# A change to a kernel

A Trainium2 kernel in Tile for eight cores. Each change is traced through the code before it is run; then its result is given, and at the end why.

## The inputs

From the reference program:

~~~python
D_MODEL = 2048
BATCH = 1
SEQ = 512
DEPTH = 1
MIX_WIDTH = D_MODEL
CONV_CH = MIX_WIDTH // 2
CONV_GROUPS = 8
CONV_K = 31
GDN_HEAD_DIM = 128
GDN_V_HEADS = (MIX_WIDTH // 2) // GDN_HEAD_DIM
GDN_QK_HEADS = GDN_V_HEADS // 2
GDN_K_WIDTH = GDN_QK_HEADS * GDN_HEAD_DIM
GDN_V_WIDTH = GDN_V_HEADS * GDN_HEAD_DIM
SHORT_CONV_K = 4
CHUNK = 64
D_FF = ((8 * D_MODEL // 3 + 255) // 256) * 256
FFN_CONV_K = 3
EPS = 1e-6
IN_WIDTH = 2 * CONV_CH + 2 * GDN_K_WIDTH + 2 * GDN_V_WIDTH + 2 * GDN_V_HEADS
kernel_name = "hymba_style_conformer_conv_gated_deltanet_convffn"
_drawn_inputs = setup_float32
def setup_float32(seed: int = 0) -> dict:
    key = jax.random.key(0)
    ks = jax.random.split(key, 24)
    L = DEPTH
    def nrm(k, shape, scale):
        return jax.random.normal(k, shape, jnp.float32) * scale
    dt = jnp.exp(jax.random.uniform(ks[10], (L, GDN_V_HEADS), jnp.float32,
                                    np.log(1e-3).astype(np.float32), np.log(1e-1).astype(np.float32)))
    return {
        "x": nrm(ks[0], (BATCH, SEQ, D_MODEL), 1.0),
        "mix_norm_g": 1.0 + nrm(ks[1], (L, D_MODEL), 0.02),
        "w_in": nrm(ks[2], (L, D_MODEL, IN_WIDTH), D_MODEL ** -0.5),
        "conv_dw_w": nrm(ks[3], (L, CONV_K, CONV_CH), CONV_K ** -0.5),
        "conv_dw_b": nrm(ks[4], (L, CONV_CH), 0.02),
        "conv_ln_g": 1.0 + nrm(ks[5], (L, CONV_CH), 0.02),
        "conv_ln_b": nrm(ks[6], (L, CONV_CH), 0.02),
        "conv_pw_w": nrm(ks[7], (L, CONV_CH, CONV_CH), CONV_CH ** -0.5),
        "conv_pw_b": nrm(ks[8], (L, CONV_CH), 0.02),
        "gdn_conv_w": nrm(ks[9], (L, SHORT_CONV_K, 2 * GDN_K_WIDTH + GDN_V_WIDTH), SHORT_CONV_K ** -0.5),
        "gdn_a_log": jnp.log(jax.random.uniform(ks[11], (L, GDN_V_HEADS), jnp.float32, 1.0, 16.0)),
        "gdn_dt_bias": dt + jnp.log(-jnp.expm1(-dt)),
        "gdn_norm_g": 1.0 + nrm(ks[12], (L, GDN_HEAD_DIM), 0.02),
        "w_out": nrm(ks[13], (L, MIX_WIDTH, D_MODEL), MIX_WIDTH ** -0.5),
        "ffn_norm_g": 1.0 + nrm(ks[14], (L, D_MODEL), 0.02),
        "w_up": nrm(ks[15], (L, D_MODEL, 2 * D_FF), D_MODEL ** -0.5),
        "ffn_conv_w": nrm(ks[16], (L, FFN_CONV_K, D_FF), FFN_CONV_K ** -0.5),
        "ffn_conv_b": nrm(ks[17], (L, D_FF), 0.02),
        "w_down": nrm(ks[18], (L, D_FF, D_MODEL), D_FF ** -0.5),
        "final_norm_g": 1.0 + nrm(ks[19], (D_MODEL,), 0.02),
    }
def setup_float32(seed=0):
    import zlib
    import numpy as np
    out = dict(_drawn_inputs(seed))
    spreads = {}
    factors = {'mix_norm_g': 3.407,
     'conv_dw_b': 19.443,
     'conv_ln_g': 44.416,
     'conv_ln_b': 52.816,
     'conv_pw_b': 35.264,
     'gdn_norm_g': 7.378,
     'ffn_norm_g': 11.71,
     'ffn_conv_b': 16.857,
     'final_norm_g': 8.491}
    for name, (base, spread) in spreads.items():
        noise = np.random.default_rng([zlib.crc32(name.encode()), seed]).standard_normal(out[name].shape)
        drawn = base * np.exp(spread * noise) if base else spread * noise
        out[name] = __import__('jax').numpy.asarray(drawn.astype(out[name].dtype))
    for name, factor in factors.items():
        out[name] = (out[name] * factor).astype(out[name].dtype)
    return out
def setup_inputs():
    return {k: jnp.asarray(v).astype(jnp.bfloat16) for k, v in setup_float32(0).items()}
~~~

## The kernel

This version passes the check below. Parts that the changes do not touch are left out, as marked.

~~~python
from concourse import mybir
import concourse.bass as bass
BF = mybir.dt.bfloat16
F32 = mybir.dt.float32
I32 = mybir.dt.int32
ALU = mybir.AluOpType
ACTF = mybir.ActivationFunctionType
GRP = [list(range(8))]
EPS = 1e-6
AX8 = ("core_a", "core_b", "hbm")
def input_shard_spec():
    return {
        "ffn_norm_g": (None, AX8),
        "conv_dw_w": (None, None, AX8),
        "conv_dw_b": (None, AX8),
        "conv_ln_g": (None, AX8),
        "conv_ln_b": (None, AX8),
        "conv_pw_w": (None, None, AX8),
        "conv_pw_b": (None, AX8),
        "w_out": (None, None, AX8),
        "ffn_conv_w": (None, None, AX8),
        "ffn_conv_b": (None, AX8),
        "w_down": (None, AX8, None),
    }
def kernel(tc, ins, outs):
    nc = tc.nc
    out = outs[0]
    PE, DVE, ACT, POOL, SP = nc.tensor, nc.vector, nc.scalar, nc.gpsimd, nc.sync
    with tc.sbuf_pool(name="keep", bufs=1) as kp, tc.psum_pool(name="ps", bufs=1) as pp:
        mix_cm = tc.sbuf_pool(name="mix", bufs=1)
        mp = mix_cm.__enter__()
        def T(shape, dt=BF, name=None, pool=None, tag=None, bufs=None):
            kw = {}
            if tag is not None:
                kw["tag"] = tag
            if bufs is not None:
                kw["bufs"] = bufs
            return (pool or mp).tile(shape, dt, name=name, **kw)
        def PS(shape, dt=F32, name=None, tag="ps", bufs=4):
            return pp.tile(shape, dt, name=name, tag=tag, bufs=bufs)
        def sync_dep(inst, on, why):
            tc.add_manual_dep(inst.ins, on.ins.name, mybir.DependencyInfo(mybir.DependencyClass.Sync, mybir.DependencyReason.DATA),
                              reason=why)
        win = ins["w_in"][0]
        x2 = [T([128, 4, 2, 512], name=f"x{i}", tag=f"x{i}") for i in range(2)]
        xsrc = ins["x"][0].rearrange("(t p) (c d) -> p t c d", p=128, c=4)
        wkq = T([128, 16, 2, 128], name="wkq", tag="w0")
        wba = T([128, 16, 16], name="wba")
        prm1 = T([16, 128], name="prm1")
        prma = T([12, 128], name="prma")
        prmc = T([31, 128], name="prmc")
        prmb = T([5, 128], name="prmb")
        prm3 = T([26, 128], name="prm3")
        alog = T([128, 2, 8], name="alog")
        ii = T([128, 128], I32, name="ii")
        jj = T([128, 128], I32, name="jj")
        epst = T([128, 1], F32, name="epst", pool=kp)
        onesb = T([128, 512], name="onesb", pool=kp)
        gw = ins["gdn_conv_w"][0]
        def xs(t, c):
            return x2[c // 2][:, t, c % 2, :]
        def ld_w(dst, off, rows=slice(0, 2048)):
            return SP.dma_start(out=dst, in_=win[rows, off].rearrange("(k p) c -> p k c", p=128))
        def rsqrt(dst, src, scale):
            n = dst.shape[0]
            ACT.activation(dst, src, ACTF.Ln, scale=scale, bias=epst[0:n])
            ACT.activation(dst, dst, ACTF.Exp, scale=-0.5)
        xg = T([128, 16, 512], name="xg")
        ss = T([128, 4, 4], F32, name="ss")
        with tc.manual_schedule():
            ACT.dma_start(out=prm1[:], in_=ins["mix_norm_g"][0].rearrange("(r c) -> r c", c=128))
            ACT.preload_act_table_set("natural_log_exp_and_others")
            POOL.iota(ii[:], [[1, 128]], base=0, channel_multiplier=0)
            POOL.iota(jj[:], [[0, 128]], base=0, channel_multiplier=1)
            SP.dma_start(out=x2[0][:, :, 0, :], in_=xsrc[:, :, 0, :])
            pid = SP.partition_id()
            hp = pid // 2
            for c in range(4):
                if c:
                    SP.dma_start(out=x2[c // 2][:, :, c % 2, :], in_=xsrc[:, :, c, :])
                rows = slice(c * 512, (c + 1) * 512)
                ld_w(wkq[:, 4 * c:4 * c + 4, 0, :], bass.ds(hp * 128 + 2560, 128), rows)
                ld_w(wkq[:, 4 * c:4 * c + 4, 1, :], bass.ds(hp * 128 + 2048, 128), rows)
            SP.dma_start(out=wba[:], in_=win[:, 5120:5136].rearrange("(k p) c -> p k c", p=128))
            wag = T([128, 16, 2, 128], name="wag", tag="w1")
            ld_w(wag[:, :, 1, :], bass.ds(pid * 128 + 1024, 128))
            ld_w(wag[:, :, 0, :], bass.ds(pid * 128, 128))
            pidg = POOL.partition_id()
            hpg = pidg // 2
            POOL.dma_start(out=prma[0:4, :], in_=gw[:, bass.ds(hpg * 128 + 512, 128)])
            POOL.dma_start(out=prma[4:8, :], in_=gw[:, bass.ds(hpg * 128, 128)])
            POOL.dma_start(out=prma[8:12, :], in_=gw[:, bass.ds(pidg * 128 + 1024, 128)])
            POOL.dma_start(out=prmc[:], in_=ins["conv_dw_w"][0])
            POOL.dma_start(out=alog[:, 0, :], in_=ins["gdn_a_log"][:, :].to_broadcast([128, 8]))
            POOL.dma_start(out=alog[:, 1, :], in_=ins["gdn_dt_bias"][:, :].to_broadcast([128, 8]))
            for i, nm in enumerate(["conv_dw_b", "conv_ln_g", "conv_ln_b", "conv_pw_b", "gdn_norm_g"]):
                POOL.dma_start(out=prmb[i:i + 1, :], in_=ins[nm][:, :])
            DVE.memset(onesb[:], 1.0)
            DVE.memset(epst[:], EPS)
            iif = T([128, 128], name="iif")
            jjf = T([128, 128], name="jjf")
            DVE.tensor_copy(iif[:], ii[:])
            DVE.tensor_copy(jjf[:], jj[:])
            identb = T([128, 128], name="identb", pool=kp)
            DVE.tensor_tensor(identb[:], iif[:], jjf[:], ALU.is_equal)
            pwarm = PS([128, 512], name="pwarm")
            for i in range(6):
                PE.matmul(pwarm[:], onesb[:, 0:128], onesb[:], start=True, stop=True)
            pst = PS([128, 16], BF, name="pst")
            PE.transpose(pst[:], prm1[:], identb[0:16, 0:16])
            gmix = T([128, 16], F32, name="gmix")
            ACT.copy(gmix[:], pst[:])
            identf = T([128, 128], F32, name="identf", pool=kp)
            DVE.tensor_tensor(identf[:], iif[:], jjf[:], ALU.is_equal)
            onesf = T([128, 128], F32, name="onesf", pool=kp)
            DVE.memset(onesf[:], 1.0)
            uf = T([128, 128], F32, name="uf")
            DVE.tensor_tensor(uf[:], iif[:], jjf[:], ALU.is_ge)
            minc = T([128, 128], name="minc")
            DVE.tensor_tensor(minc[:], iif[:], jjf[:], ALU.is_ge)
            mstr = T([128, 128], name="mstr")
            DVE.tensor_tensor(mstr[:], jjf[:], iif[:], ALU.is_gt)
            xo = T([128, 128], I32, name="xo")
            DVE.tensor_tensor(xo[:], ii[:], jj[:], ALU.bitwise_xor)
            yl = T([128, 128], name="yl")
            DVE.tensor_tensor(yl[:], xo[:], mstr[:], ALU.mult)
            cmat = T([128, 128], name="cmat")
            onesm = T([128, 128], name="onesm")
            lmask = T([128, 7, 128], name="lmask")
            tmpm = T([128, 4, 128], name="tmpm", tag="A1")
            def lm(ls):
                for l in ls:
                    DVE.tensor_scalar(tmpm[:, l % 4, :], yl[:], float(1 << l), -1.0, ALU.is_ge, ALU.mult)
                for l in ls:
                    DVE.scalar_tensor_tensor(lmask[:, l, :], yl[:], float(2 << l), tmpm[:, l % 4, :], ALU.is_lt, ALU.mult)
            def squares(c):
                for t in range(4):
                    if t % 2 == 0:
                        junk = T([128, 512], name=f"junk{c}{t}", tag="SQ", bufs=2)
                        DVE.scalar_tensor_tensor(junk[:], xs(t, c), 1.0, xs(t, c), ALU.mult, ALU.mult, accum_out=ss[:, t, c:c + 1])
                    else:
                        junk = T([128, 512], name=f"junk{c}{t}", tag="SG", bufs=2)
                        ACT.activation(junk[:], xs(t, c), ACTF.Square, accum_out=ss[:, t, c:c + 1])
            sst = T([128, 4], F32, name="sst")
            rst = T([128, 4], F32, name="rst")
            rsb = T([128, 512], F32, name="rsb")
            psr = PS([128, 512], name="psr", tag="acc")
            dgt = T([128, 4, 128], F32, name="dgt", tag="f32", bufs=5)
            def row_rstd():
                DVE.tensor_reduce(sst[:], ss[:], mybir.AxisListType.X, ALU.add)
                rsqrt(rst[:], sst[:], 1.0 / 2048)
                for c in range(4):
                    DVE.tensor_scalar(dgt[:, c, :], identf[:], rst[:, c:c + 1], None, ALU.mult)
            def row_bcast():
                for c in range(4):
                    PE.matmul(psr[:, c * 128:(c + 1) * 128], onesf[:], dgt[:, c, :], start=True, stop=True)
            psk = PS([128, 512], name="psk", tag="acc")
            psq = PS([128, 512], name="psq", tag="acc")
            dgs = T([128, 12, 128], name="dgs")
            for c in range(4):
                for kk in range(4):
                    k = 4 * c + kk
                    px = PS([128, 4, 128], BF, name=f"px{k}")
                    for t in range(4):
                        PE.transpose(px[:, t, :], xs(t, c)[:, kk * 128:(kk + 1) * 128], identb[:])
                    xv = xg[:, k, :].rearrange("p (t f) -> p t f", t=4)
                    if k % 2 == 0:
                        DVE.tensor_scalar(xv, px[:], gmix[:, k:k + 1], None, ALU.mult)
                    else:
                        ACT.activation(xv, px[:], ACTF.Copy, scale=gmix[:, k:k + 1])
                if c < 3:
                    squares(c)
                if c == 2:
                    squares(3)
                if c == 3:
                    row_rstd()
                for kk in range(4):
                    k = 4 * c + kk
                    PE.matmul(psk[:], wkq[:, k, 0, :], xg[:, k, :], start=(k == 0), stop=(k == 15))
                    PE.matmul(psq[:], wkq[:, k, 1, :], xg[:, k, :], start=(k == 0), stop=(k == 15))
                if c == 0:
                    lm((0, 1, 2, 3))
                    DVE.tensor_scalar(cmat[:], identf[:], -1.0 / 128, None, ALU.add)
                    DVE.memset(onesm[:], 1.0 / 128)
                if c == 1:
                    psta = PS([128, 12], BF, name="psta")
                    PE.transpose(psta[:], prma[:], identb[0:12, 0:12])
                    prmA = T([128, 12], F32, name="prmA")
                    DVE.tensor_copy(prmA[:], psta[:])
                    for i in range(4):
                        DVE.tensor_scalar(dgs[:, i, :], identb[:], prmA[:, i:i + 1], None, ALU.mult)
                if c == 2:
                    pstc = PS([128, 31], BF, name="pstc")
                    PE.transpose(pstc[:], prmc[:], identb[0:31, 0:31])
                    prmC = T([128, 31], F32, name="prmC")
                    ACT.copy(prmC[:], pstc[:])
            row_bcast()
            for i in range(4, 8):
                DVE.tensor_scalar(dgs[:, i, :], identb[:], prmA[:, i:i + 1], None, ALU.mult)
            dgw = T([128, 31, 128], name="dgw", tag="x0")
            for i in range(31):
                POOL.tensor_scalar(dgw[:, i, :], cmat[:], prmC[:, i:i + 1], None, ALU.mult)
        wvz = T([128, 16, 2, 128], name="wvz", tag="w2")
        ld_w(wvz[:, :, 0, :], bass.ds(pid * 128 + 3072, 128))
        ld_w(wvz[:, :, 1, :], bass.ds(pid * 128 + 4096, 128))
        wpw = T([128, 8, 128], name="wpw")
        SP.dma_start(out=wpw[:], in_=ins["conv_pw_w"][0].rearrange("(k p) c -> p k c", p=128))
        xr = T([128, 4, 256], name="xr")
        SP.dma_start(out=xr[:], in_=ins["x"][0, :, bass.ds(pid * 256, 256)].rearrange("(t p) c -> p t c", p=128))
        POOL.memset(prm3[:], 0.0)
        SP.dma_start(out=prm3[0:2, :], in_=ins["ffn_norm_g"][0].rearrange("(r c) -> r c", c=128))
        for w in range(3):
            SP.dma_start(out=prm3[2 + 5 * w:7 + 5 * w, :],
                         in_=ins["ffn_conv_w"][0, w, 0:640].rearrange("(r c) -> r c", c=128))
        SP.dma_start(out=prm3[17:22, :], in_=ins["ffn_conv_b"][0, 0:640].rearrange("(r c) -> r c", c=128))
        SP.dma_start(out=prm3[22:25, 0:64], in_=ins["ffn_conv_w"][0, :, 640:704])
        SP.dma_start(out=prm3[25:26, 0:64], in_=ins["ffn_conv_b"][:, 640:704])
        g8 = T([8, 256], name="g8")
        SP.dma_start(out=g8[:], in_=ins["final_norm_g"][:].rearrange("(q f) -> q f", q=8))
        chain = []
        wup = T([128, 16, 2, 704], name="wup", pool=kp)
        wupt = T([128, 16, 2, 64], name="wupt", pool=kp)
        for k in range(0, 16, 2):
            rows = slice(k * 128, (k + 2) * 128)
            for s in range(2):
                d = SP.dma_start(out=wup[:, k:k + 2, s, :],
                                 in_=ins["w_up"][0, rows, bass.ds(pid * 704 + 5632 * s, 704)].rearrange(
                                     "(k p) c -> p k c", p=128))
                if len(chain) > 1:
                    sync_dep(d, chain[-2], "few loads in flight, so that exchanges do not queue behind them")
                chain.append(d)
        wo = [T([128, 8, 256], name=f"wo{i}", pool=kp, tag=f"xgh1{i}") for i in range(2)]
        def load_wo():
            for i in range(2):
                SP.dma_start(out=wo[1 - i][:], in_=ins["w_out"][0, 1024 - 1024 * i:2048 - 1024 * i, :].rearrange(
                    "(k p) c -> p k c", p=128))
        ENG = {mybir.EngineType.PE, mybir.EngineType.Activation, mybir.EngineType.DVE}
        man = tc.manual_schedule(engines=ENG)
        man.__enter__()
        def clampy(src, nm, n=512):
            y = T([128, n], name=f"y{nm}", tag="YC", bufs=2)
            DVE.tensor_scalar(y[:], src, -43.0, None, ALU.max)
            return y
        def sig1(y, nm, n=512):
            e = T([128, n], F32, name=f"e{nm}", tag="f32", bufs=5)
            ACT.activation(e[:], y[:], ACTF.Exp, scale=-1.0)
            return e
        def sig2(e):
            ACT.activation(e[:], e[:], ACTF.Ln, bias=1.0)
        def sig3(e, nm, n=512):
            g = T([128, n], name=f"g{nm}", tag="SG", bufs=2)
            ACT.activation(g[:], e[:], ACTF.Exp, scale=-1.0)
            return g
        def sigm(y, nm, n=512):
            e = sig1(y, nm, n)
            sig2(e)
            return sig3(e, nm, n)
        def scaled(psrc, nm):
            buf = T([128, 515], name=f"cb{nm}")
            DVE.memset(buf[:, 0:3], 0.0)
            DVE.tensor_tensor(buf[:, 3:515], psrc[:], rsb[:], ALU.mult)
            return buf
        def short_conv(buf, d0, nm, t0=0, n=512):
            pc = PS([128, n], name=f"pc{nm}")
            for j in range(4):
                PE.matmul(pc[:], dgs[:, d0 + j, :], buf[:, t0 + j:t0 + j + n], start=(j == 0), stop=(j == 3))
            return pc
        class Proj:
            def __init__(self, w, s, nm, tk=slice(0, 512)):
                self.w, self.s, self.nm, self.tk, self.p = w, s, nm, tk, None
            def go(self, k0, k1):
                if self.p is None:
                    self.p = PS([128, self.tk.stop - self.tk.start], name=f"pj{self.nm}", tag="acc")
                for k in range(k0, k1):
                    PE.matmul(self.p[:], self.w[:, k, self.s, :], xg[:, k, self.tk], start=(k == 0), stop=(k == 15))
        pg, pa = Proj(wag, 1, "g"), Proj(wag, 0, "a")
        pv = Proj(wvz, 0, "v")
        pz = [Proj(wvz, 1, f"z{h}", slice(256 * h, 256 * h + 256)) for h in range(2)]
# ... lines 279 to 294 left out
        yy = T([128, 2, 4], F32, name="yy")
        DVE.tensor_scalar(yy[:, 0, :], as_[:], al[:, 1:2], None, ALU.add)
        DVE.tensor_scalar(yy[:, 1, :], bs[:], -1.0, None, ALU.mult)
        ya = T([128, 2, 4], F32, name="ya")
# ... lines 299 to 309 left out
        sp = T([128, 2, 4], F32, name="sp")
        DVE.scalar_tensor_tensor(sp[:], yy[:], 0.0, yl2[:], ALU.max, ALU.add)
        gg = T([128, 4], F32, name="gg")
        DVE.tensor_scalar(gg[:], sp[:, 0, :], ea[:], -1.0, ALU.mult, ALU.mult)
# ... lines 314 to 358 left out
        nl = T([128, 7, 4, 128], name="nl", tag="x1")
        idb2 = identb[:].unsqueeze(1).to_broadcast([128, 2, 128])
        ptt = PS([128, 4, 128], BF, name="ptt")
        tn = [T([128, 2, 128], name=f"tn0{h}", tag=f"tn{h}", bufs=2) for h in range(2)]
        tt = [T([128, 2, 128], name=f"tt0{h}", tag=f"tt{h}", bufs=2) for h in range(2)]
        def level_mask(l, h):
            cs = slice(2 * h, 2 * h + 2)
            (DVE if l < 2 else POOL).tensor_tensor(nl[:, l, cs], lb[:, cs], lmask[:, l, :].unsqueeze(1).to_broadcast([128, 2, 128]), ALU.mult)
        for h in range(2):
# ... lines 368 to 372 left out
            level_mask(0, h)
            DVE.tensor_tensor(tn[h][:], nl[:, 0, cs], idb2, ALU.add)
        for h in range(2):
            cs = slice(2 * h, 2 * h + 2)
            for c in range(2):
                PE.transpose(ptt[:, 2 * h + c, :], tn[h][:, c, :], identb[:])
            pv.go(6 + 2 * h, 8 + 2 * h)
            ACT.copy(tt[h][:], ptt[:, cs])
# ... lines 381 to 383 left out
        def later(fn, cost=0.0):
            fill.append((cost, fn))
        def F(us):
            while fill and us > 0:
                cost, fn = fill.pop(0)
                fn()
                us -= cost
            while fill and fill[0][0] == 0.0:
                fill.pop(0)[1]()
        def mm(pj, k0, k1):
            for k in range(k0, k1):
                later(lambda k=k: pj.go(k, k + 1), 0.263 * (pj.tk.stop - pj.tk.start) / 512)
        V = {}
        def sig_steps(key, y, n=512):
            def a():
                V["e" + key] = sig1(y(), key, n)
            def b():
                sig2(V["e" + key])
            def c():
                V["g" + key] = sig3(V["e" + key], key, n)
            return a, b, c
        def ag_in():
            V["ag"] = T([128, 512], name="ag", tag="A2")
            DVE.tensor_tensor(V["ag"][:], pg.p[:], rsb[:], ALU.mult)
            V["yag"] = clampy(V["ag"][:], "a")
        def ub_in():
            av = T([128, 512], name="av", tag="A1")
            DVE.tensor_tensor(av[:], pa.p[:], rsb[:], ALU.mult)
            ub = T([128, 542], name="ub")
            DVE.memset(ub[:, 0:30], 0.0)
            DVE.tensor_tensor(ub[:, 30:542], V["ga"][:], av[:], ALU.mult)
            V["ub"] = ub
        def facs():
            fac = T([128, 4, 4], F32, name="fac")
            DVE.tensor_copy(fac[:, 0, :], lnb[:])
            DVE.tensor_copy(fac[:, 3, :], pgr[:, :, 127])
            DVE.tensor_tensor(fac[:, 1, :], lnb[:], gc[:], ALU.add)
            DVE.tensor_tensor(fac[:, 2, :], fac[:, 3, :], gc[:], ALU.subtract)
            V["ef"] = T([128, 4, 4], F32, name="ef")
            ACT.activation(V["ef"][:], fac[:], ACTF.Exp)
            V["dmn"] = T([128, 4, 128], F32, name="dmn", tag="dmn")
            DVE.tensor_scalar(V["dmn"][:], dif[:], 0.0, None, ALU.min)
        def eg_():
            V["eg"] = T([128, 4, 128], name="eg")
            ACT.activation(V["eg"][:], pgr[:], ACTF.Exp)
        def dT_():
            V["dT"] = T([128, 4, 128], name="dT")
            ACT.activation(V["dT"][:], V["dmn"][:], ACTF.Exp)
            DVE.tensor_tensor(V["dT"][:], V["dT"][:], minc[:].unsqueeze(1).to_broadcast([128, 4, 128]), ALU.mult)
        def dgs_v():
            for i in range(8, 12):
                DVE.tensor_scalar(dgs[:, i, :], identb[:], prmA[:, i:i + 1], None, ALU.mult)
        prm = T([128, 5], F32, name="prm")
        cb = T([128, 1], F32, name="cb")
        def col(i):
            return prm[:, i:i + 1]
        def conv_par():
            pstb = PS([128, 5], BF, name="pstb")
            PE.transpose(pstb[:], prmb[:], identb[0:5, 0:5])
            DVE.tensor_copy(prm[:], pstb[:])
            dwb = T([128, 1], name="dwb")
            DVE.tensor_copy(dwb[:], pstb[:, 0:1])
            V["dwb"] = dwb
        def conv_par2():
            dwb = V["dwb"]
            pcb = PS([128, 1], name="pcb")
            PE.matmul(pcb[:], cmat[:], dwb[:], start=True, stop=True)
            DVE.tensor_copy(cb[:], pcb[:])
        pus = {}
        def conv_mm(h, j):
            if j == 0:
                pus[h] = PS([128, 256], name=f"pu{h}", tag="acc")
            PE.matmul(pus[h][:], dgw[:, j, :], V["ub"][:, j + 256 * h:j + 256 * h + 256], start=(j == 0), stop=(j == 30))
        def gather(dst, src, stream, pat="R p f -> S p R f"):
            with tc.collective(replica_groups=GRP, shared_outs=[dst], sems=1, stream=stream) as cc:
                inc = cc.remote_dma_broadcast_einops(dst, src, remote_sem=cc.sems[0], repeat=pat)
                cc.wait_inc(cc.sems[0], inc, acquire=[dst])
# ... lines 461 to 463 left out
        def tail(h):
            W = {}
            def s1():
                W["sq"] = T([128, 256], name=f"sqc{h}", tag="SQ", bufs=2)
                ACT.activation(W["sq"][:], pus[h][:], ACTF.Square, bias=cb[:])
            def s2():
                pvr = PS([128, 256], name=f"pvr{h}")
                PE.matmul(pvr[:], onesm[:], W["sq"][:], start=True, stop=True)
                W["rl"] = T([128, 256], F32, name=f"rl{h}", tag="f32", bufs=5)
                rsqrt(W["rl"][:], pvr[:], 1.0)
            def s3(mid=None):
                un = T([128, 256], F32, name=f"un{h}", tag="f32", bufs=5)
                DVE.scalar_tensor_tensor(un[:], pus[h][:], cb[:], W["rl"][:], ALU.add, ALU.mult)
                if mid:
                    mid()
                DVE.tensor_scalar(un[:], un[:], col(1), col(2), ALU.mult, ALU.add)
                W["un"] = un
                W["y"] = clampy(un[:], f"u{h}", 256)
            def s4(*mids):
                e = sig1(W["y"], f"u{h}", 256)
                if mids:
                    mids[0]()
                sig2(e)
                if mids:
                    mids[1]()
                W["g"] = sig3(e, f"u{h}", 256)
            def s5():
                um = T([128, 256], name=f"umine{h}")
                DVE.tensor_tensor(um[:], W["un"][:], W["g"][:], ALU.mult)
                gather(uall[:, :, h * 256:(h + 1) * 256], um[:], f"u{h}")
            return s1, s2, s3, s4, s5
        pps = {}
        def pointwise(h, k0=0, k1=8):
            tk = slice(h * 256, (h + 1) * 256)
            if k0 == 0:
                pps[h] = PS([128, 256], name=f"pp{h}", tag="acc")
            pp_ = pps[h]
            for k in range(k0, k1):
                PE.matmul(pp_[:], wpw[:, k, :], uall[:, k, tk], start=(k == 0), stop=(k == 7))
            if k1 < 8:
                return
            am = T([128, 256], name=f"amine{h}")
            ACT.activation(am[:], pp_[:], ACTF.Identity, bias=col(3))
            gather(aall[:, :, tk], am[:], f"a{h}")
        def kt():
            pkt = PS([128, 4, 128], BF, name="pkt")
            for c in range(4):
                PE.transpose(pkt[:, c, :], kn[:, c, :], identb[:])
            kT = T([128, 4, 128], name="kT", tag="YC", bufs=2)
            ACT.copy(kT[:], pkt[:])
            V["kbg"] = T([128, 4, 128], name="kbg")
            V["kd"] = T([128, 4, 128], name="kd")
            for nm, i in (("kbg", 1), ("kd", 2)):
                POOL.tensor_tensor(V[nm][:], kT[:], V["ef"][:, i, :].unsqueeze(2).to_broadcast([128, 4, 128]), ALU.mult)
        def v1():
            V["vb0"] = scaled(pv.p, "v")
        def v2():
            V["pcv"] = short_conv(V["vb0"], 8, "v")
            V["yv"] = clampy(V["pcv"][:], "v")
        def v4():
            pvt = PS([128, 4, 128], BF, name="pvt")
            for c in range(4):
                PE.transpose(pvt[:, c, :], V["vs"][:, c * 128:(c + 1) * 128], identb[:])
            V["vb"] = T([128, 4, 128], name="vb")
            for c in range(4):
                DVE.tensor_scalar(V["vb"][:, c, :], pvt[:, c, :], V["ef"][:, 0, c:c + 1], None, ALU.mult)
        def q2():
            V["pcq"] = short_conv(qb, 4, "q")
            V["yq"] = clampy(V["pcq"][:], "q")
        def v3():
            V["vs"] = T([128, 512], name="sv")
            DVE.tensor_tensor(V["vs"][:], V["pcv"][:], V["gv"][:], ALU.mult)
        def q3():
            V["qs"] = T([128, 512], name="sq")
            DVE.tensor_tensor(V["qs"][:], V["pcq"][:], V["gq"][:], ALU.mult)
            V["sqq"] = T([128, 512], name="sqq", tag="SQ", bufs=2)
            DVE.tensor_tensor(V["sqq"][:], V["qs"][:], V["qs"][:], ALU.mult)
        def q4():
            pn = PS([128, 512], name="pnq")
            PE.matmul(pn[:], onesb[:, 0:128], V["sqq"][:], start=True, stop=True)
            r = T([128, 512], F32, name="rq", tag="f32", bufs=5)
            rsqrt(r[:], pn[:], 1.0)
            V["qn"] = T([128, 4, 128], name="qn")
            DVE.scalar_tensor_tensor(V["qn"][:].rearrange("p c f -> p (c f)"), V["qs"][:], 128.0 ** -0.5, r[:], ALU.mult, ALU.mult)
        def q5():
            pqk = PS([128, 4, 128], name="pqk")
            for c in range(4):
                PE.matmul(pqk[:, c, :], kn[:, c, :], V["qn"][:, c, :], start=True, stop=True)
            V["qk"] = T([128, 4, 128], name="qk")
            DVE.tensor_tensor(V["qk"][:], pqk[:], V["dT"][:], ALU.mult)
            V["qg"] = T([128, 4, 128], name="qg")
            POOL.tensor_tensor(V["qg"][:], V["qn"][:], V["eg"][:], ALU.mult)
        zs = T([128, 512], name="zs")
        def z1(h):
            tk = slice(h * 256, h * 256 + 256)
            V[f"zz{h}"] = T([128, 256], name=f"zz{h}", tag=f"A{2 - h}")
            DVE.tensor_tensor(V[f"zz{h}"][:], pz[h].p[:], rsb[:, tk], ALU.mult)
            V[f"yz{h}"] = clampy(V[f"zz{h}"][:], f"z{h}", 256)
        z3 = [sig_steps(f"z{h}", lambda h=h: V[f"yz{h}"], 256) for h in range(2)]
        def z2(h):
            DVE.tensor_tensor(zs[:, h * 256:h * 256 + 256], V[f"zz{h}"][:], V[f"gz{h}"][:], ALU.mult)
        t0, t1 = tail(0), tail(1)
        def cm(h, j0, j1):
            for j in range(j0, j1):
                later(lambda j=j: conv_mm(h, j), 0.131)
        prf = T([128, 26], F32, name="prf", pool=kp)
        gfin = T([128, 256], name="gfin", pool=kp)
        bsum = T([128, 128], F32, name="bsum", pool=kp)
        def ffn_par():
            pst3 = PS([128, 26], BF, name="pst3")
            PE.transpose(pst3[:], prm3[:], identb[0:26, 0:26])
            DVE.tensor_copy(prf[:], pst3[:])
        def ffn_sel():
            selq = T([128, 128], name="selq")
            xm = T([128, 128], I32, name="xm", tag="YC", bufs=2)
            DVE.tensor_scalar(xm[:], ii[:], 7, None, ALU.bitwise_and)
            DVE.tensor_tensor(selq[:], xm[:], jj[:], ALU.is_equal)
            DVE.tensor_scalar(bsum[:], xo[:], 8.0, None, ALU.is_lt)
            V["selq"] = selq
        def ffn_par2():
            selq = V["selq"]
            pgf = PS([128, 256], name="pgf")
            PE.matmul(pgf[:], selq[0:8, :], g8[:], start=True, stop=True)
            ACT.copy(gfin[:], pgf[:])
        x1g, ssr, xres, p1s, xbs = [], [], [], {}, []
        def wo_1(h, m, k0, k1):
            tk = slice(h * 256, (h + 1) * 256)
            w, src = (wo[1], oall) if h == 0 else (wo[0], aall)
            if k0 < 0:
                p1s[h, m] = PS([128, 256], name=f"p1{h}{m}", tag="acc")
                for t in range(2):
                    PE.matmul(p1s[h, m][:, t * 128:(t + 1) * 128], xr[:, 2 * h + t, m * 128:(m + 1) * 128], identb[:],
                              start=(t == 0), stop=False, skip_group_check=True)
            for k in range(max(k0, 0), k1):
                PE.matmul(p1s[h, m][:], w[:, k, m * 128:(m + 1) * 128], src[:, k, tk], start=False, stop=False,
                          skip_group_check=True)
        def send(dst, src, stream, pat):
            with tc.collective(replica_groups=GRP, shared_outs=[dst], sems=1, stream=stream) as cc:
                inc = cc.remote_dma_broadcast_einops(dst, src, remote_sem=cc.sems[0], repeat=pat)
                cc.wait_inc(cc.sems[0], inc, acquire=[dst])
        def wo_2(h):
            tk = slice(h * 256, (h + 1) * 256)
            w, src = (wo[0], aall) if h == 0 else (wo[1], oall)
            xb = T([128, 2, 256], name=f"xb{h}", pool=kp)
            xgm = T([128, 2, 256], name=f"xgm{h}", pool=kp)
            sqx = T([128, 2, 256], name=f"sqx{h}", tag="SQ", bufs=2)
            xgh = [T([128, 8, 256], name=f"xgh{h}{m}", pool=kp, tag=f"xgh{h}{m}") for m in range(2)]
            ssm = T([1, 256], F32, name=f"ssm{h}", pool=kp)
            ssh = T([8, 256], F32, name=f"ssh{h}", pool=kp)
            pss = PS([1, 256], name=f"pss{h}")
            xbs.append(xb)
            x1g.append(xgh)
            ssr.append(ssh)
            for m in range(2):
                p1 = p1s[h, m]
                for k in range(8):
                    PE.matmul(p1[:], w[:, k, m * 128:(m + 1) * 128], src[:, k, tk], start=False,
                              stop=(k == 7), skip_group_check=True)
                if m == 0:
                    DVE.tensor_scalar(xgm[:, m, :], p1[:], prf[:, m:m + 1], None, ALU.mult)
                else:
                    ACT.activation(xgm[:, m, :], p1[:], ACTF.Copy, scale=prf[:, m:m + 1])
                send(xgh[m][:], xgm[:, m, :], f"x{h}{m}", "R p t -> S p R t")
            for m in range(2):
                ACT.activation(sqx[:, m, :], p1s[h, m][:], ACTF.Square)
                V["gate"] = DVE.tensor_copy(xb[:, m, :], p1s[h, m][:])
            def rest():
                for m in range(2):
                    PE.matmul(pss[:], onesb[:, 0:1], sqx[:, m, :], start=(m == 0), stop=(m == 1))
                DVE.tensor_copy(ssm[:], pss[:])
                send(ssh[:], ssm[:], f"x{h}0", "R p t -> S (R p) t")
            return rest
        pgus = {}
        def up_mm(h, m, halves=(0, 1)):
            def xk(k):
                return x1g[h][k % 2][:, k // 2, :]
            ks = list(range(0, 16, 2)) + list(range(1, 16, 2))
            if m < 5:
                if (h, m) not in pgus:
                    pgus[h, m] = PS([128, 2, 256], name=f"pgu{h}{m}", tag="acc")
                pgu = pgus[h, m]
                for half in halves:
                    for s in range(2):
                        for k in ks[8 * half:8 * half + 8]:
                            PE.matmul(pgu[:, s, :], wup[:, k, s, m * 128:m * 128 + 128], xk(k),
                                      start=(s == 0 and k == 0), stop=(k == 15), skip_group_check=True)
            else:
                pgu = PS([128, 256], name=f"pgu{h}{m}", tag="acc")
                for k in ks:
                    PE.matmul(pgu[:], wupt[:, k].rearrange("p s f -> p (s f)"), xk(k), start=(k == 0), stop=(k == 15))
            pgus[(h, m)] = pgu
        def put(*items):
            for it in items:
                if callable(it):
                    later(it)
                elif callable(it[0]):
                    later(*it)
                elif it[0] is conv_in:
                    cm(*it[1:])
                else:
                    mm(*it)
        conv_in = object()
        a3, q3s, v3s = (sig_steps("a", lambda: V["yag"]), sig_steps("q", lambda: V["yq"]), sig_steps("v", lambda: V["yv"]))
        CV = conv_in
        put((q2, 1.05), ag_in, (pv, 10, 14), facs, (pv, 14, 16), v1, a3[0], dgs_v, (pa, 0, 2), (conv_par, 0.1), a3[1], eg_,
            lambda: lm((4, 5, 6)), (pa, 2, 4), (conv_par2, 0.05), a3[2], q3s[0], (pa, 4, 8), q3s[1], (v2, 1.05), v3s[0],
            (pa, 8, 12), q3s[2], (pa, 12, 16), v3s[1], ub_in, q3, v3s[2], (kt, 0.27), (pz[0], 0, 8), v3, (q4, 0.27), (pz[0], 8, 12), (CV, 0, 0, 8), dT_,
            (v4, 0.27), (CV, 0, 8, 20), load_wo)
        for l in range(1, 7):
            m2, tn2, tt2 = [], [], []
            for h in range(2):
                pm = PS([128, 2, 128], name=f"pm{l}{h}")
                for c in range(2):
                    PE.matmul(pm[:, c, :], nl[:, l, 2 * h + c, :], tt[h][:, c, :], start=True, stop=True)
                m = T([128, 2, 128], name=f"m2{l}{h}", tag=f"m2{h}", bufs=2)
                ACT.copy(m[:], pm[:])
                m2.append(m)
            if l < 6:
                for h in range(2):
                    level_mask(l + 1, h)
            F(0.8)
            for h in range(2):
                p = PS([128, 2, 128], name=f"pt{l}{h}")
                for c in range(2):
                    PE.matmul(p[:, c, :], tn[h][:, c, :], m2[h][:, c, :], start=True, stop=(h == 0))
                    if h == 1:
                        PE.matmul(p[:, c, :], identb[:], tt[h][:, c, :], start=False, stop=True)
                t_ = T([128, 2, 128], name=f"tt{l}{h}", tag=f"tt{h}", bufs=2)
                if h == 0:
                    DVE.tensor_tensor(t_[:], p[:], tt[h][:], ALU.add)
                else:
                    ACT.copy(t_[:], p[:])
                tt2.append(t_)
                if l < 6:
                    p = PS([128, 2, 128], name=f"pq{l}{h}")
                    for c in range(2):
                        PE.matmul(p[:, c, :], m2[h][:, c, :], tn[h][:, c, :], start=True, stop=True)
                    t_ = T([128, 2, 128], name=f"tn{l}{h}", tag=f"tn{h}", bufs=2)
                    DVE.tensor_tensor(t_[:], p[:], tn[h][:], ALU.add)
                    tn2.append(t_)
            F(0.6)
            tt = tt2
            tn = tn2
        def tts(c):
            return tt[c // 2][:, c % 2, :]
        F(1000.0)
        man2 = tc.manual_schedule(engines=ENG)
        man2.__enter__()
        ef, kbg, kd, vb = (V[n] for n in ("ef", "kbg", "kd", "vb"))
        def conv1(j0, j1):
            for j in range(j0, j1):
                conv_mm(1, j)
        for j in range(20, 31):
            conv_mm(0, j)
        t0[0]()
        pw_ = PS([128, 4, 128], name="pw_")
        for c in range(1, 3):
            PE.matmul(pw_[:, c, :], tts(c), kbg[:, c, :], start=True, stop=True)
        pwT = PS([128, 4, 128], name="pwT")
        for c in range(1, 4):
            PE.matmul(pwT[:, c, :], kbg[:, c, :], tts(c), start=True, stop=True)
        pu2 = PS([128, 4, 128], name="pu2")
        uu = T([128, 4, 128], name="uu")
        for c in range(3):
            PE.matmul(pu2[:, c, :], tts(c), vb[:, c, :], start=True, stop=True)
        q5()
        qk, qg = V["qk"], V["qg"]
        wt = T([128, 4, 128], name="wt")
        ACT.copy(wt[:, 1:3], pw_[:, 1:3])
        ACT.copy(uu[:, 0:3], pu2[:, 0:3])
# ... lines 734 to 741 left out
        for c in range(1, 3):
            DVE.scalar_tensor_tensor(aT[:, c, :], identf[:], ef[:, 3, c:c + 1], pA[:, c, :], ALU.mult, ALU.subtract)
        st = T([128, 4, 128], name="st")
        pvn = [PS([128, 2, 128], name=f"pvn{h}") for h in range(2)]
        po = [PS([128, 2, 128], name=f"po{h}") for h in range(2)]
        vn = [T([128, 2, 128], name=f"vn{h}") for h in range(2)]
        def vnew(c):
            PE.matmul(pvn[c // 2][:, c % 2, :], tts(c), vb[:, c, :], start=True, stop=(c == 0))
            if c > 0:
                PE.matmul(pvn[c // 2][:, c % 2, :], nwT[:, c, :], st[:, c, :], start=False, stop=True)
        def outp(c):
            PE.matmul(po[c // 2][:, c % 2, :], vn[c // 2][:, c % 2, :], qk[:, c, :], start=True, stop=(c == 0))
            if c > 0:
                PE.matmul(po[c // 2][:, c % 2, :], st[:, c, :], qg[:, c, :], start=False, stop=True)
        O = [{}, {}]
        def nrm_a(h):
            O[h]["sq"] = T([128, 256], name=f"osq{h}", tag="SQ", bufs=2)
            ACT.activation(O[h]["sq"][:], po[h][:].rearrange("p c f -> p (c f)"), ACTF.Square)
        def nrm_b(h):
            O[h]["pos"] = PS([128, 256], name=f"pos{h}")
            PE.matmul(O[h]["pos"][:], onesm[:], O[h]["sq"][:], start=True, stop=True)
        def nrm_c1(h):
            O[h]["ro"] = T([128, 256], F32, name=f"ro{h}", tag="f32", bufs=5)
            ACT.activation(O[h]["ro"][:], O[h]["pos"][:], ACTF.Ln, bias=epst[:])
        def nrm_c2(h):
            ACT.activation(O[h]["ro"][:], O[h]["ro"][:], ACTF.Exp, scale=-0.5)
        def nrm_c(h):
            nrm_c1(h)
            nrm_c2(h)
        def nrm_d(h):
            tk = slice(h * 256, (h + 1) * 256)
            rz = T([128, 256], F32, name=f"rz{h}", tag="f32", bufs=5)
            DVE.scalar_tensor_tensor(rz[:], O[h]["ro"][:], col(4), zs[:, tk], ALU.mult, ALU.mult)
            om = T([128, 256], name=f"omine{h}")
            DVE.tensor_tensor(om[:], po[h][:].rearrange("p c f -> p (c f)"), rz[:], ALU.mult)
            gather(oall[:, :, tk], om[:], f"o{h}")
        def state(c):
            pS = PS([128, 128], name=f"pS{c}")
            PE.matmul(pS[:], kd[:, c, :], uu[:, c, :], start=True, stop=(c == 0))
            if c > 0:
                PE.matmul(pS[:], aT[:, c, :], st[:, c, :], start=False, stop=True)
            DVE.tensor_copy(st[:, c + 1, :], pS[:])
        conv1(0, 3)
        state(0)
        vnew(0)
        pz[0].go(14, 16)
        conv1(3, 4)
        state(1)
        vnew(1)
        ACT.copy(vn[0][:], pvn[0][:])
        def mid():
            conv1(4, 8)
            state(2)
        t0[2](mid)
        outp(0)
        outp(1)
        nrm_a(0)
        conv1(8, 12)
        nrm_b(0)
        z1(0)
        t0[3]()
        nrm_c(0)
        t0[4]()
        conv1(12, 16)
        vnew(2)
        vnew(3)
        ACT.copy(vn[1][:], pvn[1][:])
        z3[0][0]()
        z3[0][1]()
        z3[0][2]()
        z2(0)
        nrm_d(0)
        conv1(16, 31)
        pz[1].go(0, 8)
        pointwise(0)
        t1[0]()
        t1[1]()
        ffn_par()
        ffn_sel()
        wo_1(0, 0, -1, 0)
        outp(2)
        outp(3)
        nrm_a(1)
        pz[1].go(8, 11)
        ffn_par2()
        wo_1(0, 1, -1, 0)
        nrm_b(1)
        nrm_c(1)
        pz[1].go(11, 13)
        t1[2]()
        t1[3]()
        t1[4]()
        wo_1(0, 0, 0, 8)
        wo_1(0, 1, 0, 8)
        rest0 = wo_2(0)
        pz[1].go(13, 16)
        z1(1)
        for f in z3[1]:
            f()
        pointwise(1)
        rest0()
        z2(1)
        nrm_d(1)
        up_mm(0, 0)
        wo_1(1, 0, -1, 8)
        wo_1(1, 1, -1, 8)
        wo_2(1)()
        man2.__exit__(None, None, None)
        mix_cm.__exit__(None, None, None)
        late_cm = tc.sbuf_pool(name="late", bufs=1, reuse_waits="tile")
        lp = late_cm.__enter__()
        act = T([128, 6, 512], name="act", pool=lp)
        gus = [T([128, 2, 514], name=f"gu{m}", pool=lp) for m in range(6)]
        for m in range(6):
            DVE.memset(gus[m][:, 0, 0:2], 0.0)
        DVE.memset(act[64:128, 5, :], 0.0)
        rs2 = []
        def rstd2(h):
            pr2 = PS([128, 256], name=f"pr2{h}")
            PE.matmul(pr2[:], onesf[0:8, :], ssr[h][:], start=True, stop=True)
            r2 = T([128, 256], F32, name=f"r2{h}", pool=lp)
            rsqrt(r2[:], pr2[:], 1.0 / 2048)
            rs2.append(r2)
        def up(h, m):
            if (h, m) not in pgus:
                up_mm(h, m)
            up_a(h, m)
            up_b(h, m)
        acts = {}
        def up_a(h, m):
            M = 128 if m < 5 else 64
            gu = gus[m]
            o = h * 256
            pgu = pgus[(h, m)]
            if m == 0:
                rstd2(h)
            if m < 5:
                DVE.tensor_tensor(gu[:, :, 2 + o:258 + o], pgu[:], rs2[h][:].unsqueeze(1).to_broadcast([128, 2, 256]), ALU.mult)
            else:
                for s in range(2):
# ... lines 882 to 890 left out
            c2 = T([128, 256], name=f"c2{h}{m}", pool=lp, tag="c2", bufs=2)
            DVE.tensor_scalar(c1[0:M], gu[0:M, 0, o:o + 256], ws[0], bb, ALU.mult, ALU.add)
            DVE.scalar_tensor_tensor(c2[0:M], gu[0:M, 0, o + 1:o + 257], ws[1], c1[0:M], ALU.mult, ALU.add)
            c3 = T([128, 256], name=f"c3{h}{m}", pool=lp, tag="c3", bufs=2)
            DVE.scalar_tensor_tensor(c3[0:M], gu[0:M, 0, o + 2:o + 258], ws[2], c2[0:M], ALU.mult, ALU.add)
            e = T([128, 256], F32, name=f"fe{h}{m}", pool=lp, tag="fe", bufs=2)
            c5 = T([128, 256], name=f"c5{h}{m}", pool=lp, tag="c5", bufs=2)
# ... lines 898 to 905 left out
        def up_b(h, m):
            M = 128 if m < 5 else 64
            sl, c4 = acts[h, m]
            DVE.tensor_tensor(act[0:M, m, h * 256:h * 256 + 256], sl[0:M], c4[0:M], ALU.mult)
# ... lines 910 to 929 left out
        def down(t):
            down_mm(t)
            reduce_rows(t)
        def reduce_rows(t):
            part = parts[t]
            red = T([128, 256], name=f"red{t}", pool=lp)
            with tc.collective(replica_groups=GRP, shared_outs=[red[:]], shared_ins=[part[:]], sems=1, stream=f"s{t}") as cc:
                inc = cc.remote_dma_broadcast_einops(red[:], part[:], remote_sem=cc.sems[0],
                                                     reduce="R (S j) (q f) -> S (j q) f", sizes=dict(q=8), op=ALU.add)
                cc.wait_inc(cc.sems[0], inc, acquire=[red[:]], acquire_for_writing=[part[:]])
            rows[t] = red
        def swap(t):
            r8 = T([128, 8, 256], name=f"r8{t}", pool=lp)
            part = parts[t]
            with tc.collective(replica_groups=GRP, shared_outs=[r8[:]], sems=1, stream=f"s{t}") as cc:
                inc = cc.remote_dma_broadcast_einops(r8[:], part[:], remote_sem=cc.sems[0],
                                                     rearrange="R (S j) (q f) -> S (j q) R f", sizes=dict(q=8))
                cc.wait_inc(cc.sems[0], inc, acquire=[r8[:]])
            rows[t] = r8
        def fin_a(t):
            sy = T([128, 1], F32, name=f"sy{t}", pool=lp, tag="sy", bufs=2)
            jk = T([128, 256], name=f"jk{t}", pool=lp, tag="jk", bufs=2)
            if t < 3:
                y = T([128, 256], F32, name=f"y{t}", pool=lp, tag="y", bufs=2)
                DVE.tensor_tensor(y[:], rows[t][:], xres[t // 2][:, t % 2, :], ALU.add)
            else:
                y = PS([128, 256], name=f"y{t}", tag="acc")
                PE.matmul(y[:], identb[:], xres[t // 2][:, t % 2, :], start=True, stop=False)
                for r_ in range(8):
                    PE.matmul(y[:], identb[:], rows[t][:, r_, :], start=False, stop=(r_ == 7))
            ACT.activation(jk[:], y[:], ACTF.Square, accum_out=sy[:])
            O2[t] = [y, sy]
        def fin_b(t):
            pf = PS([128, 1], name=f"pf{t}")
            PE.matmul(pf[:], bsum[:], O2[t][1][:], start=True, stop=True)
            rf = T([128, 1], F32, name=f"rf{t}", pool=lp, tag="rf", bufs=2)
            rsqrt(rf[:], pf[:], 1.0 / 2048)
            yg = T([128, 256], F32, name=f"yg{t}", pool=lp, tag="yg", bufs=2)
            DVE.tensor_tensor(yg[:], O2[t][0][:], gfin[:], ALU.mult)
            O2[t] = yg, rf
# ... lines 970 to 982 left out
        def final(t):
            fin_a(t)
            fin_b(t)
            fin_c(t)
# ... lines 987 to 990 left out
        tc.add_manual_dep(wt_i.ins, V["gate"].ins.name, mybir.DependencyInfo(mybir.DependencyClass.NoSync, mybir.DependencyReason.DATA),
                          reason="its load comes late")
        for h in range(2):
            xb = xbs[h]
            pxt = PS([128, 2, 256], BF, name=f"pxt{h}")
            for t in range(2):
                for m in range(2):
                    PE.transpose(pxt[:, t, m * 128:(m + 1) * 128], xb[:, m, t * 128:(t + 1) * 128], identb[:])
            xrow = T([128, 2, 256], name=f"xrow{h}", pool=kp)
            gate = ACT.copy(xrow[:], pxt[:])
# ... lines 1001 to 1061 left out
~~~

## The check

Each version is built for the chip and then run in the instruction-level simulator with its race detector on. The run must end, and the outputs must be finite and agree with the reference within bounds. A version can fail by a data race, a semaphore race, a deadlock, NaN or inf, wrong values, a read of memory that it has not written, or a refusal by the build. The simulator fills memory that was never written with NaN and refuses most reads of bytes that still belong to an earlier tile. Tile gives a tile its slot at its first write; tiles of one tag take their slots in the order in which the code first writes them, while other ready work may be reordered; a deadlock over slots is found when the kernel is built.

## Change 1, to the kernel above

~~~diff
--- before.py
+++ after.py
@@ -97,6 +97,8 @@
                 POOL.dma_start(out=prmb[i:i + 1, :], in_=ins[nm][:, :])
             DVE.memset(onesb[:], 1.0)
             DVE.memset(epst[:], EPS)
+            onesm = T([128, 128], name="onesm")
+            DVE.memset(onesm[:], 1.0 / 128)
             iif = T([128, 128], name="iif")
             jjf = T([128, 128], name="jjf")
             DVE.tensor_copy(iif[:], ii[:])
@@ -125,7 +127,6 @@
             yl = T([128, 128], name="yl")
             DVE.tensor_tensor(yl[:], xo[:], mstr[:], ALU.mult)
             cmat = T([128, 128], name="cmat")
-            onesm = T([128, 128], name="onesm")
             lmask = T([128, 7, 128], name="lmask")
             tmpm = T([128, 4, 128], name="tmpm", tag="A1")
             def lm(ls):
@@ -154,6 +155,7 @@
             def row_bcast():
                 for c in range(4):
                     PE.matmul(psr[:, c * 128:(c + 1) * 128], onesf[:], dgt[:, c, :], start=True, stop=True)
+            lm((0, 1, 2))
             psk = PS([128, 512], name="psk", tag="acc")
             psq = PS([128, 512], name="psq", tag="acc")
             dgs = T([128, 12, 128], name="dgs")
@@ -178,25 +180,21 @@
                     k = 4 * c + kk
                     PE.matmul(psk[:], wkq[:, k, 0, :], xg[:, k, :], start=(k == 0), stop=(k == 15))
                     PE.matmul(psq[:], wkq[:, k, 1, :], xg[:, k, :], start=(k == 0), stop=(k == 15))
-                if c == 0:
-                    lm((0, 1, 2, 3))
-                    DVE.tensor_scalar(cmat[:], identf[:], -1.0 / 128, None, ALU.add)
-                    DVE.memset(onesm[:], 1.0 / 128)
                 if c == 1:
                     psta = PS([128, 12], BF, name="psta")
                     PE.transpose(psta[:], prma[:], identb[0:12, 0:12])
                     prmA = T([128, 12], F32, name="prmA")
                     DVE.tensor_copy(prmA[:], psta[:])
-                    for i in range(4):
-                        DVE.tensor_scalar(dgs[:, i, :], identb[:], prmA[:, i:i + 1], None, ALU.mult)
                 if c == 2:
                     pstc = PS([128, 31], BF, name="pstc")
                     PE.transpose(pstc[:], prmc[:], identb[0:31, 0:31])
                     prmC = T([128, 31], F32, name="prmC")
                     ACT.copy(prmC[:], pstc[:])
             row_bcast()
-            for i in range(4, 8):
+            DVE.tensor_scalar(cmat[:], identf[:], -1.0 / 128, None, ALU.add)
+            for i in range(8):
                 DVE.tensor_scalar(dgs[:, i, :], identb[:], prmA[:, i:i + 1], None, ALU.mult)
+            lm((3,))
             dgw = T([128, 31, 128], name="dgw", tag="x0")
             for i in range(31):
                 POOL.tensor_scalar(dgw[:, i, :], cmat[:], prmC[:, i:i + 1], None, ALU.mult)
@@ -812,9 +810,9 @@
         z2(0)
         nrm_d(0)
         conv1(16, 31)
+        t1[0]()
         pz[1].go(0, 8)
         pointwise(0)
-        t1[0]()
         t1[1]()
         ffn_par()
         ffn_sel()
~~~

### Trace

1. The hunks, in order.
 - Hunk 1 creates `onesm` and its `DVE.memset` before `iif`.
 - Hunk 2 drops the old tile line for `onesm`.
 - Hunk 3 adds `lm((0, 1, 2))` on DVE before the chunk loop. It touches `yl`, `tmpm` (tag `A1`) and `lmask`.
 - Hunk 4 removes `lm((0, 1, 2, 3))`, the `cmat` write, the `onesm` memset and the `dgs` 0–3 scalings from the loop. After `row_bcast()` it writes `cmat`, `dgs` 0–7 and `lm((3,))`.
 - Hunk 5 moves `t1[0]()` ahead of `pz[1].go(0, 8)` and `pointwise(0)`. It touches tag `SQ`, `pus[1]`, `cb` and the ACT order.

2. `onesm`: does each reader still find bytes under that name? The readers are `s2` and `nrm_b`, both far later. One tile line remains, shape [128, 128] in BF, and the memset covers all of it. DVE may write bf16 SBUF, and no second tile of that name survives. Closed by `DVE.memset(onesm[:], 1.0 / 128)`.

3. Early `lm`: is every operand written? `yl` comes from `xo` and `mstr`, written on DVE just above, and these come from the iota tiles. The call follows the `def lm`, `lmask` and `tmpm` lines.
 - First trip, l=0: `tmpm[:, 0, :]` gets (yl>=1)·-1, then `lmask[:, 0, :]` gets (yl<2) times it.
 - Last trip, l=2: slot 2, thresholds 4 and 8.
 Each slot read was written in the same call. These instructions need no PSUM and no PE result, so DVE cannot stall here on work behind it.

4. Late `lm((3,))`: l % 4 = 3, so `tmpm[:, 3, :]` is written and read, with thresholds 8 and 16. `lmask[:, 3, :]` is needed by `level_mask(3, h)`, which the l=2 trip of the level loop issues, much later. The later `lm((4, 5, 6))` uses slots 0, 1 and 2, so all seven masks exist exactly once. Could `A1` pass to another tile first? In the printed code, the next `A1` tile is `av` in `ub_in`, and the `put` list places that after `lm((4, 5, 6))`. Any `A1` use in the omitted lines 279–294 or 314–358 would already have come before `lm((4, 5, 6))` in the base; both old and new level 3 precede those lines.

5. `cmat`: does POOL read it before its new write? `dgw` reads `cmat[:]` in `POOL.tensor_scalar`, written after the moved `DVE.tensor_scalar(cmat[:], identf[:], -1.0 / 128, None, ALU.add)`. Tile records the DVE-to-POOL dependency from that order. Between the old and new places, the printed code has no reader: the loop uses `identb`, `gmix`, `wkq`, `xg`. `conv_par2` is later still. The values do not change.

6. `dgs`: `prmA` is copied at c=1, and `range(8)` runs after the loop. Trip 0 writes `dgs[:, 0, :]`, trip 4 writes index 4, trip 7 index 7; `dgs_v` still writes 8–11. Readers go through `short_conv`, defined later; the printed q call uses 4–7 and the v call 8–11. The k call must sit in omitted lines after that definition, so 0–3 are written first. `prmA` is F32 in a single tile with no shared tag printed, so it survives.

7. Does removing DVE work from the loop upset PSUM slots? The `ps` order stays pwarm, pst, px0–7, psta, px8–11, pstc, px12–15. `psta` still has its `DVE.tensor_copy` reader and `pstc` its `ACT.copy`. `row_rstd` precedes c=3's matmuls as before, and the moved DVE instructions depend only on finished inputs. No circle forms.

8. `t1[0]` earlier: are its inputs complete? `conv1(16, 31)` ends at j=30 with `stop=(j == 30)`, right before the call, so `pus[1]` is complete in issue order and Tile adds the PE-to-ACT wait. `cb` was written in `conv_par2`.

9. Does its `SQ` slot circle? The nearest `SQ` writes are `sqc0`, `osq0`, then `sqc1`, the same order as before, since `pz` and `pointwise` create none. `sqc0` is read by `s2` of tail 0, whose call is not printed, though it must precede `t0[2](mid)`, which reads `W["rl"]`. `osq0` is read by `nrm_b(0)`. Both reads precede the call.

10. ACT order: the square now precedes the `am` activation. It waits only on convolution matmuls already issued on PE, not on `uall`, so `am` is not blocked by anything that needs `am`. The `acc` order remains pu1, pz1, pp0, p100, p101, and `pus[1]` stays live until `t1[2]`, as before. The Trainium skill's PSUM page says two engines in one bank and quadrant collide. Here `pus[1]`, `pz[1].p` and `pps[0]` are separate live tiles in separate banks, so PE may run on.

11. No shape or buffer count grows, so space is unaffected. The riskiest new access is POOL reading the late `cmat`; the write after `row_bcast()` precedes it and covers the whole tile. No fault was found in any hunk, so the forecast is a pass.

Verdict before the run: it passes the check (chance of passing: 95 in 100).

### Result

The version passed the check.

## Why change 1 passed

A near version read memory that it had not written, or went out of bounds:

~~~text
concourse.bass_interp.WorkerFailure: Worker process crashed during simulation: 1 (exit code 1), 2 (exit code 1), 3 (exit code 1), 4 (exit code 1), 5 (exit code 1), 6 (exit code 1), 7 (exit code 1), 8 (exit code 1)
Worker 1 raised RuntimeError: Attempt to read data for sbuf tensor lmask_192 (id: 36) accessed memory that's uninitialized
(The other workers' errors are in this exception's `raised`, and on stderr.)
~~~

From that version to this one:

~~~diff
--- before.py
+++ after.py
@@ -195,4 +195,5 @@
             for i in range(8):
                 DVE.tensor_scalar(dgs[:, i, :], identb[:], prmA[:, i:i + 1], None, ALU.mult)
+            lm((3,))
             dgw = T([128, 31, 128], name="dgw", tag="x0")
             for i in range(31):
@@ -664,5 +665,5 @@
         CV = conv_in
         put((q2, 1.05), ag_in, (pv, 10, 14), facs, (pv, 14, 16), v1, a3[0], dgs_v, (pa, 0, 2), (conv_par, 0.1), a3[1], eg_,
-            lambda: lm((3, 4, 5, 6)), (pa, 2, 4), (conv_par2, 0.05), a3[2], q3s[0], (pa, 4, 8), q3s[1], (v2, 1.05), v3s[0],
+            lambda: lm((4, 5, 6)), (pa, 2, 4), (conv_par2, 0.05), a3[2], q3s[0], (pa, 4, 8), q3s[1], (v2, 1.05), v3s[0],
             (pa, 8, 12), q3s[2], (pa, 12, 16), v3s[1], ub_in, q3, v3s[2], (kt, 0.27), (pz[0], 0, 8), v3, (q4, 0.27), (pz[0], 8, 12), (CV, 0, 0, 8), dT_,
             (v4, 0.27), (CV, 0, 8, 20), load_wo)
~~~

The place most likely to break is `lmask[:, 3, :]`, since its write was pulled out of the chunk loop. The l=2 trip of the level loop calls `level_mask(3, h)`, a POOL read, before that trip's `F(0.8)`. The added `lm((3,))` stands after `row_bcast()`, in code traced before the level loop, so the write comes first and Tile orders POOL behind DVE.

The near version left level 3 to the fill list, in `lambda: lm((3, 4, 5, 6))`. By the printed costs, and if the left-out lines around `fill` add nothing, the l=1 trip pops `q2`, `ag_in` and three of the `pv` steps. The lambda is reached only in the l=2 trip's `F(0.6)`, after the read. The message names `lmask`, not the level, but level 3 is the only level whose write differs between the two versions, and the version with `lm((3,))` passed. The same count puts `lm((4, 5, 6))` before the l=3 trip reads level 4.

In the kernel before the change, `lm((0, 1, 2, 3))` at c == 0 protected it. The rule comes from the code and the message: a read traced ahead of its write gets no dependency on it and finds unwritten bytes.

On a chip. No chip run of this version is shown, and a pass in the simulator leaves that open.

The trace in hindsight. The forecast was right. Step 4 decided it: it pairs `lm((3,))` with `level_mask(3, h)` in "the l=2 trip" and shows each mask written once. Step 11 calls the late `cmat` the riskiest access, whereas the near run shows that level 3's mask was the tight one. Step 4 did not count the fill list for levels 4 to 6, lines the change leaves alone; the count holds. Steps 4, 6 and 9 lean in part on left-out lines (`A1` uses, the k call of `short_conv`, the `s2` call of tail 0); the pass settles these doubts for the simulator.

To carry over. When a change moves a setup write such as a mask level, find the first trip that reads that level and check that the write is issued earlier, counting the costs by hand if it goes through a deferred list.
